# A change to a kernel

A Trainium2 kernel in raw Bass. Each change is traced through the code before it is run; then its result is given, and at the end why.

## The inputs

From the reference program:

~~~python
D_MODEL = 1024
BATCH = 1
SEQ = 256
DEPTH = 2
DEC_BATCH = 8
DEC_SEQ = 16
PAST_LEN = 128
CHUNK = 64
Q_BLOCK = 128
EPS = 1e-6
N_MOD = 6
POOL_GROUPS = 4
POOL_GDIM = 64
POOL_WIDTH = POOL_GROUPS * POOL_GDIM
POOL_WINDOWS = (2, 4, 8, 16)
POOL_HIST = max(POOL_WINDOWS) - 1
GMLP_GROUPS = 4
GMLP_GDIM = 64
GMLP_WIDTH = GMLP_GROUPS * GMLP_GDIM
GMLP_CHUNK = 128
ATT_HEADS = 4
ATT_QK_DIM = 64
ATT_V_DIM = 128
ATT_QK_WIDTH = ATT_HEADS * 2 * ATT_QK_DIM
ATT_WIDTH = ATT_HEADS * ATT_V_DIM
MIX_WIDTH = POOL_WIDTH + GMLP_WIDTH + ATT_WIDTH
IN_WIDTH = POOL_WIDTH + 2 * GMLP_WIDTH + 2 * ATT_QK_WIDTH + ATT_WIDTH
SPLIT_POINTS = (POOL_WIDTH, POOL_WIDTH + GMLP_WIDTH, POOL_WIDTH + 2 * GMLP_WIDTH,
                POOL_WIDTH + 2 * GMLP_WIDTH + ATT_QK_WIDTH,
                POOL_WIDTH + 2 * GMLP_WIDTH + 2 * ATT_QK_WIDTH)
REL_BUCKETS = 32
REL_MAX_DIST = 128
PEER_HEADS = 8
PEER_NKEYS = 128
PEER_EXPERTS = PEER_NKEYS * PEER_NKEYS
PEER_HALF = 128
PEER_TOPK = 16
def setup_inputs(seed: int = 0) -> dict:
    key = jax.random.key(seed)
    ks = jax.random.split(key, 32)
    f32 = jnp.float32
    D = D_MODEL
    def nrm(k, shape, s):
        return jax.random.normal(k, shape, f32) * s
    return {
        'x_prompt': nrm(ks[0], (BATCH, SEQ, D), 1.0),
        'x_sample': nrm(ks[1], (DEC_BATCH, DEC_SEQ, D), 1.0),
        'c_prompt': nrm(ks[2], (BATCH, D), 1.0),
        'c_sample': nrm(ks[3], (DEC_BATCH, D), 1.0),
        'cache_k': nrm(ks[4], (DEPTH, DEC_BATCH, PAST_LEN, ATT_HEADS, 2 * ATT_QK_DIM), 1.0),
        'cache_v': nrm(ks[5], (DEPTH, DEC_BATCH, PAST_LEN, ATT_HEADS, ATT_V_DIM), 1.0),
        'state_pool': nrm(ks[6], (DEPTH, DEC_BATCH, POOL_HIST, POOL_WIDTH), 1.0),
        'rel_bias': nrm(ks[7], (REL_BUCKETS, ATT_HEADS), 0.2),
        'w_ada': nrm(ks[8], (DEPTH, D, N_MOD * D), 0.5 * D ** -0.5),
        'b_ada': nrm(ks[9], (DEPTH, N_MOD * D), 0.02),
        'g_norm': 1.0 + nrm(ks[10], (DEPTH, 2, D), 0.05),
        'w_in': nrm(ks[11], (DEPTH, D, IN_WIDTH), D ** -0.5),
        'w_out': nrm(ks[12], (DEPTH, MIX_WIDTH, D), MIX_WIDTH ** -0.5),
        'w_pool': nrm(ks[13], (DEPTH, POOL_GROUPS, POOL_GDIM, POOL_GDIM), POOL_GDIM ** -0.5),
        's_pool': 1.0 + nrm(ks[14], (DEPTH, POOL_WIDTH), 0.1),
        'g_gv': 1.0 + nrm(ks[15], (DEPTH, GMLP_WIDTH), 0.05),
        'w_s': nrm(ks[16], (DEPTH, GMLP_GROUPS, GMLP_CHUNK, GMLP_CHUNK), GMLP_CHUNK ** -0.5),
        'b_s': 1.0 + nrm(ks[17], (DEPTH, GMLP_GROUPS, GMLP_CHUNK), 0.1),
        'g_qk': 1.0 + nrm(ks[18], (DEPTH, 2, ATT_QK_DIM), 0.05),
        'lam_vecs': nrm(ks[19], (DEPTH, 4, ATT_QK_DIM), 0.1),
        'g_sub': 1.0 + nrm(ks[20], (DEPTH, ATT_WIDTH), 0.05),
        'w_pq': nrm(ks[21], (DEPTH, D, PEER_HEADS * PEER_QDIM), D ** -0.5),
        'sub_keys': nrm(ks[22], (DEPTH, PEER_HEADS, 2, PEER_NKEYS, PEER_HALF), PEER_HALF ** -0.5),
        'u_tab': nrm(ks[23], (DEPTH, PEER_EXPERTS, D), D ** -0.5),
        'v_tab': nrm(ks[24], (DEPTH, PEER_EXPERTS, D), PEER_HEADS ** -0.5),
    }
def setup_inputs(seed=0):
    import zlib
    import numpy as np
    out = dict(_drawn_inputs(seed))
    spreads = {}
    factors = {'s_pool': 2.756, 'lam_vecs': 5.106, 'g_sub': 4.292, 'b_s': 3.014}
    for name, (base, spread) in spreads.items():
        noise = np.random.default_rng([zlib.crc32(name.encode()), seed]).standard_normal(out[name].shape)
        drawn = base * np.exp(spread * noise) if base else spread * noise
        out[name] = __import__('jax').numpy.asarray(drawn.astype(out[name].dtype))
    for name, factor in factors.items():
        out[name] = (out[name] * factor).astype(out[name].dtype)
    return out
~~~

## The kernel

This version passes the check below. Parts that the changes do not touch are left out, as marked.

~~~python
import math
from contextlib import ExitStack
import numpy as np
import concourse.bass as bass
from concourse import mybir
F32 = mybir.dt.float32
R32 = mybir.dt.float32r
BF16 = mybir.dt.bfloat16
U32 = mybir.dt.uint32
ALU = mybir.AluOpType
ACT = mybir.ActivationFunctionType
AX = mybir.AxisListType
DEPTH, D, P = 2, 1024, 128
SEQ, NB, NS, PAST = 256, 8, 16, 128
T = SEQ + NB * NS
TT = T // P
KD = D // P
EPS = 1e-6
HIST = 15
SEG = HIST + NS
LINE = HIST + SEQ + NB * SEG
NMOD = 6
C9 = 1 + NB
H = 4
IN_W = 2304
CHUNK = 64
NK = 256
PH, TOPK, NKEY = 8, 16, 128
# ... lines 29 to 31 left out
DIST = 512
C_ID, C_ONE, C_BLK, C_MP, C_MS, C_IOTA, C_F128, C_F16, C_SEL, C_CNT = 0, 128, 256, 384, 512, 640, 768, 896, 1024, 1033
C_N = C_CNT + 2 * LINE
Q_BADA, Q_GN, Q_SP, Q_GQK, Q_GSUB, Q_BS, Q_GGV, Q_LAM = 0, 48, 64, 66, 68, 72, 328, 584
Q_N = Q_LAM + 256
UR = 4
PAIR = 2
NTILE = NKEY
PRE = 24
POST = 8
GT = 64
NG = T // GT
# ... lines 44 to 57 stand in the diff
    with ctx:
        here = [(nc.sbuf_base + 63) // 64 * 64]
        def at(name, shape, off, dt=F32):
            return nc.alloc_sbuf_tensor_at(name, [P] + shape, dt, offset=off)
        def own(name, shape, dt=F32):
            size = int(np.prod(shape)) * (2 if dt == BF16 else 4)
            t = at(name, shape, here[0], dt)
            here[0] += (size + 31) // 32 * 32
            return t
        def both(name, shape, off):
            return at(name, shape, off), at(name + "_lo", shape, off, R32)
        cst = own("cst", [C_N])
        par = [own(f"par{l}", [Q_N]) for l in range(DEPTH)]
        xT = own("xT", [KD, T])
        HH = here[0]
        hh = own("hh", [KD, T], R32)
        HT = here[0]
        hT = own("hT", [KD, T])
        hl = at("hl", [KD, T], HT, R32)
        mods = [own(f"mods{l}", [NMOD * KD, C9]) for l in range(DEPTH)]
        IT = here[0]
# ... lines 79 to 81 left out
        lam = own("lam", [4 + 128])
        zero = own("zero", [T], BF16)
        st = own("st", [160])
        resid = own("resid", [NB * NS])
        A0 = here[0]
        B0 = A0 + 65536 + TT * H * NK * 4
        win, win_lo = both("win", [KD, IN_W], A0)
# ... lines 89 to 91 left out
        bias = at("bias", [TT, H, NK], A0 + 65536)
# ... lines 93 to 105 left out
        qkT = at("qkT", [2 * H, T], B0)
        who = [at(f"who{s}", [KD, P], B0 + s * 4096, R32) for s in range(2)]
        qpad = at("qpad", [H, NB, 2 * NS], B0 + 12288)
        whz = [at(f"whz{s}", [KD, 256], B0 + 12288 + s * 8192, R32) for s in range(2)]
        zaE = at("zaE", [2, LINE], B0 + 28672)
        zuT = at("zuT", [2, T], B0 + 32832)
        zv = at("zv", [TT, 256], B0 + 35904)
        vtok = at("vtok", [TT, 512], B0 + 38976)
        W1 = B0 + 45120
        sq = at("sq", [KD, T], W1)
        s2 = at("s2", [2, LINE], W1)
        s4 = at("s4", [2, LINE], W1 + 4160)
# ... lines 118 to 124 stand in the diff
        rs2 = at("rs2", [H * P], W1 + 16384 + 4096)
        wsT = at("wsT", [2, H, P], W1 + 22528)
        wpl = at("wpl", [2, 64], W1 + 26624)
        assert W1 + 27136 <= nc.sbuf_usable_end, (W1 + 27136, nc.sbuf_usable_end)
        sc = at("sc", [TT, 2 * PH, NKEY], B0)
        pick = [at(f"pick{t}", [3, P], B0 + t * 8192) for t in range(TT)]
        cand = at("cand", [PH, TOPK, TOPK], B0 + 24576)
        oh = [at(f"oh{s}", [TOK, 1 + GP, P], B0 + 24576 + s * 4096, BF16) for s in range(2)]
        gP = [at(f"gP{n}", [T], B0 + 32768 + n * 1536) for n in range(GP)]
        gR = at("gR", [T], B0 + 32768 + GP * 1536, BF16)
        eq = at("eq", [PH, TOPK, TOPK], B0 + 32768)
# ... lines 136 to 153 left out
        ps = ctx.enter_context(nc.psum_tensor("ps", [P, 8, 512], F32))
        line_d = nc.dram_tensor("bias_line", (H, DIST), F32, kind="Internal").ap()
        bias_d = nc.dram_tensor("bias_scratch", (P, TT, H, NK), F32, kind="Internal").ap()
        act_d = nc.dram_tensor("act_scratch", (NTILE, P, T), F32, kind="Internal").ap()
# ... lines 158 to 162 left out
        ld_const, ld_x, ld_small, ld_attn, ld_wout, ld_bias, st_line, st_bias, st_out = (
            sem(n) for n in ("ld_const", "ld_x", "ld_small", "ld_attn", "ld_wout", "ld_bias", "st_line", "st_bias", "st_out"))
# ... lines 165 to 172 left out
        w_hi, w_lo, w_used, h_hi, h_lo, y_hi, y_lo = (sem(n) for n in ("w_hi", "w_lo", "w_used", "h_hi", "h_lo", "y_hi", "y_lo"))
        sq_done, ss_pe, ms_done, rt_done, h_done, x_done = (
            sem(n) for n in ("sq_done", "ss_pe", "ms_done", "rt_done", "h_done", "x_done"))
        z_pe, z_ev, hist_zero, qpad_zero = sem("z_pe"), sem("z_ev"), sem("hist_zero"), sem("qpad_zero")
        qksq, qkss, qkms, qkrt, qk_done = (sem(n) for n in ("qksq", "qkss", "qkms", "qkrt", "qk_done"))
        pool_d, pool_pe, pool_ev = sem("pool_d"), sem("pool_pe"), sem("pool_ev")
        ws_done, vms_done, vrt_done, vn_done, gm_pe, gm_done = (
            sem(n) for n in ("ws_done", "vms_done", "vrt_done", "vn_done", "gm_pe", "gm_done"))
        lamdot, lamexp, qpad_done = sem("lamdot"), sem("lamexp"), sem("qpad_done")
        lg_pe, mx_done, exp_done, a_done, tr_pe, tr_ev, pv_pe = (
            sem(n) for n in ("lg_pe", "mx_done", "exp_done", "a_done", "tr_pe", "tr_ev", "pv_pe"))
        osq, oss, oms, ort, o_done, wo_pe = (sem(n) for n in ("osq", "oss", "oms", "ort", "o_done", "wo_pe"))
# ... lines 185 to 194 left out
            def step(ins, s):
                ins.then_inc(s, 1)
                count[s.name] = count.get(s.name, 0) + 1
                eng.wait_ge(s, count[s.name])
# ... lines 199 to 204 left out
        def _(sp):
            for dst, src in ((cT, a["cT"]), (cst, a["cst"]), (par[0], a["par"][0]), (par[1], a["par"][1])):
                sp.dma_start(dst[:], src).then_inc(ld_const, 16)
# ... lines 208 to 220 left out
            for l in range(DEPTH):
# ... lines 222 to 227 left out
                sp.dma_start(wsT[:], a["wsT"][l]).then_inc(ld_small, 16)
                sp.dma_start(wpl[:], a["wpool"][l]).then_inc(ld_small, 16)
                for c in range(2):
                    sp.dma_start(line8[c][:, :, 0:HIST], a["spT"][l, :, c]).then_inc(ld_small, 16)
                sp.wait_ge(z_pe, ZN * L)
                sp.wait_ge(st_bias, 16)
                sp.dma_start(bias[:], bias_d).then_inc(ld_attn, 16)
                sp.dma_start(ckT[:], a["ckT"][l]).then_inc(ld_attn, 16)
                sp.dma_start(cv[:], a["cv"][l]).then_inc(ld_attn, 16)
                sp.dma_start(wout[:], a["wout"][l]).then_inc(ld_wout, 16)
                sp.wait_ge(z_ev, ZN * L)
                for t in range(TT):
                    sp.dma_start(o["v_out"][l, t], vtok[:, t, :]).then_inc(st_out, 16)
                for c in range(2):
                    sp.dma_start(o["pool_p"][l, c], zaE[:, c, SEQ:SEQ + HIST]).then_inc(st_out, 16)
                    sp.dma_start(o["pool_s"][l, c], line8[c][:, :, NS:SEG]).then_inc(st_out, 16)
                sp.wait_ge(qk_done, 2 * L)
                sp.dma_start(o["k_out"][l], qkT[:, H:2 * H, :]).then_inc(st_out, 16)
                sp.wait_ge(vn_done, L)
                sp.dma_start(o["gv"][l], zv[:, TT - 1, :]).then_inc(st_out, 16)
                sp.wait_ge(pv_pe, TT * L)
# ... lines 249 to 255 left out
                sp.wait_ge(st_out, 16 * 9 * L)
# ... lines 257 to 279 left out
            sp.dma_start(o["y"], xT[:]).then_inc(st_out, 16)
            sp.wait_ge(st_out, 16 * (DEPTH * 9 + 1))
        @block.gpsimd
        def _(g):
            sub = nc.gpsimd.tensor_tensor
            g.memset(zero[:], 0.0).then_inc(zero_done, 1)
            g.memset(brev[:, 0, :, P:NK], NEG).then_inc(bias_init, 1)
            g.memset(brev[:, 2, :, P:NK], NEG).then_inc(bias_init, 1)
            for l in range(DEPTH):
# ... lines 289 to 293 left out
                g.memset(zaE[:, :, 0:HIST], 0.0).then_inc(hist_zero, 1)
                def low_h(n):
                    for k in range(KD):
                        g.wait_ge(h_hi, KD * n + k + 1)
                        sub(hl[:, k], hT[:, k], hh[:, k].bitcast(F32), ALU.subtract).then_inc(h_lo, 1)
                def low(n, raw, lo, hi):
                    g.wait_ge(w_hi, WG * l + n + 1)
                    sub(lo, raw, hi.bitcast(F32), ALU.subtract).then_inc(w_lo, 1)
# ... lines 302 to 305 left out
                g.wait_ge(z_pe, ZN * L)
                g.memset(qpad[:], 0.0).then_inc(qpad_zero, 1)
# ... lines 308 to 317 left out
                with g.Fori(0, NTILE // UR) as i:
                    for s in range(UR):
                        g.wait_ge(u_hi, UR * i + (s + ub + 1))
                        sub(uring[s][1][:], uring[s][0][:], uhi[s % 2][:].bitcast(F32), ALU.subtract).then_inc(u_lo, 1)
                with g.Fori(0, NTILE // UR) as i:
                    for s in range(UR):
                        g.wait_ge(v_hi, UR * i + (s + ub + 1))
                        sub(vring[s][1][:], vring[s][0][:], vhi[s % 2][:].bitcast(F32), ALU.subtract).then_inc(v_lo, 1)
        @block.scalar
        def _(act):
            step = counted(act)
            def copy(dst, src, **k):
                return act.activation(dst, src, ACT.Copy, **k)
# ... lines 331 to 338 left out
            def toeplitz(q0, nq, t, k0, nk, first):
                src = bass.AP(line_d.tensor, DIST // 2 + first - (nq - 1), [[1, nq], [DIST, H], [1, nk]])
                act.dma_start(brev[q0:q0 + nq, t, :, k0:k0 + nk], src).then_inc(ld_bias, 16)
# ... lines 342 to 346 left out
            for x in range(2 * DEPTH * NMOD):
# ... lines 348 to 350 left out
                copy(mpart[x % 2][:], ps[:, 2 + x % 2, :]).then_inc(adm_ev, 1)
# ... lines 352 to 354 left out
            def square(n, k):
                if n:
                    act.wait_ge(x_done, KD * n + k + 1 - KD)
                act.activation(sq[:, k, :], xT[:, k, :], ACT.Square).then_inc(sq_done, 1)
            def root(n):
                act.wait_ge(ms_done, n + 1)
                act.activation(rs[:, 0, :], rs[:, 0, :], ACT.Sqrt).then_inc(rt_done, 1)
            def high_h(n):
                for k in range(KD):
                    act.wait_ge(h_done, KD * n + k + 1)
                    copy(hh[:, k], hT[:, k]).then_inc(h_hi, 1)
            for l in range(DEPTH):
                L = l + 1
                def high(n, dst, src):
                    if WG * l + n >= 2:
                        act.wait_ge(w_used, WG * l + n - 1)
                        act.wait_ge(w_lo, WG * l + n - 1)
                    copy(dst, src).then_inc(w_hi, 1)
                def high_in(n):
# ... lines 374 to 376 left out
                    high(n, whz[n % 2][:, :, 0:w], win[:, :, c:c + w])
                if l == 0:
                    act.wait_ge(ld_x, 16)
                    act.wait_ge(ada_tr, 2 * DEPTH * NMOD)
                for k in range(KD):
                    if k == KD // 2:
                        high_in(0)
                    square(2 * l, k)
                root(2 * l)
# ... lines 386 to 440 stand in the diff
                    if n == 2:
                        act.wait_ge(o_done, TT * L)
                        for h in range(H):
                            copy(hh[:, 4 + h], hT[:, 4 + h]).then_inc(y_hi, 1)
                    high(W_OUT + n, who[n % 2][:], wout[:, :, n * P:(n + 1) * P])
                    if n >= 3:
                        square(2 * l + 1, n - 3)
                def high_pq(n):
                    act.wait_ge(ld_wpq[n // PH], 16 * (2 - n // PH) * L)
                    high(W_PQ + n, uhi[n % 2][:], wpq[n // PH][0][:, :, n % PH * P:(n % PH + 1) * P])
                def scores_out(u):
                    act.wait_ge(sc_pe, 2 * PH * l + u + 1)
                    copy(sc[:, :, u, :], ps[:, 4 + u % 2, 0:T].rearrange("p (t k) -> p t k", t=TT)).then_inc(sc_ev, 1)
# ... lines 454 to 459 left out
                for u in range(2 * PH):
# ... lines 461 to 463 left out
                    copy(q2[u % 2][:], ps[:, u % 2, 0:T]).then_inc(q2_ev, 1)
# ... lines 465 to 470 left out
                def high_u(i, s):
                    act.wait_ge(ld_u[s % UR], 16 * i + (16 * (s // UR) + 16 * (NTILE // UR) * l + 16))
                    if isinstance(i, int) and UR * i + s < 2:
                        act.wait_ge(w_used, WG * L)
                        act.wait_ge(w_lo, WG * L)
# ... lines 476 to 478 left out
                    copy(uhi[s % 2][:], uring[s % UR][0][:]).then_inc(u_hi, 1)
                def gelu(i, s, first=False):
# ... lines 481 to 484 left out
                    if s % 2:
                        act.wait_ge(gelu_done, UR * i + (s + ub + 1))
                        dst = act_d[bass.ds(UR * i + (s - 1), PAIR)].rearrange("i j t -> j i t")
                        act.dma_start(dst, aout[s // 2][:]).then_inc(st_a[s // 2], 16)
                def softmax(t):
                    act.wait_ge(tvs_done, TT * l + t + 1)
                    act.activation(tv[:], tv[:], ACT.Exp).then_inc(texp_done, 1)
# ... lines 492 to 507 left out
                def store_gates(n, at):
                    src = gst[n % 2][:, bass.ds(at, NKEY // PIECES), :]
                    act.dma_start(gate_d[n, :, bass.ds(at, NKEY // PIECES), :], src).then_inc(st_g[n % 2], 16)
                for n in range(NG):
# ... lines 512 to 515 left out
                    with act.Fori(first, first + PIECES) as i:
                        for s in range(UR):
# ... lines 518 to 520 left out
                            src = ps[:, 2 + s % 2, :].rearrange("p (t i) -> p i t", t=TOK)
                            copy(stage[:, :, bass.ds(UR * TOK * i + TOK * (s - PRE - TPG * n), TOK)], src).then_inc(g_ev, 1)
# ... lines 523 to 528 left out
                def high_v(i, s):
# ... lines 530 to 536 left out
                    copy(vhi[s % 2][:], vring[s % UR][0][:]).then_inc(v_hi, 1)
                def high_w(i, s, first=False):
# ... lines 539 to 541 left out
                    copy(wvhi[s % 2][:], wv[s % 2][0][:]).then_inc(wv_hi, 1)
# ... lines 543 to 573 left out
        def _(dve):
            step = counted(dve)
            chain = dve_chain
            tt, ts, stt, red = nc.vector.tensor_tensor, nc.vector.tensor_scalar, nc.vector.scalar_tensor_tensor, nc.vector.tensor_reduce
# ... lines 578 to 595 left out
            def low(c, w, n):
                dve.wait_ge(y_hi, n)
                tt(hl[:, c:c + w], hT[:, c:c + w], hh[:, c:c + w].bitcast(F32), ALU.subtract).then_inc(y_lo, 1)
# ... lines 599 to 631 left out
            for l in range(DEPTH):
                L = l + 1
                lam_init = 0.8 - 0.6 * math.exp(-0.3 * l)
                pl = par[l]
                norm(2 * l)
                dve.wait_ge(ld_small, 16 * 4 * L)
                for c, mc in enumerate((C_MP, C_MS)):
                    ins = tt(wsT[:, c], wsT[:, c], cst[:, mc:mc + P].unsqueeze(1).broadcast_to([P, H, P]), ALU.mult)
                step(ins, ws_done)
                lv = pl[:, Q_LAM:Q_LAM + 256].rearrange("p (a b d) -> p a b d", a=2, b=2)
                lt = lam[:, 4:132].rearrange("p (a d) -> p a d", a=2)
                step(tt(lt, lv[:, :, 0, :], lv[:, :, 1, :], ALU.mult), chain)
                step(red(lam[:, 0:2], lt, AX.X, ALU.add), lamdot)
                step(ts(pl[:, Q_GSUB:Q_GSUB + H], pl[:, Q_GSUB:Q_GSUB + H], 1.0 - lam_init, None, ALU.mult), chain)
                for g in range(2):
                    dve.wait_ge(qkss, 2 * l + g + 1)
                    step(ts(rs[:], ps[:, 4:8, 0:T], 1.0 / 64, EPS, ALU.mult, ALU.add), qkms)
                    dve.wait_ge(qkrt, 2 * l + g + 1)
# ... lines 650 to 655 stand in the diff
                step(tt(s8[:, 7:LINE], s4[:, 1, 7:LINE], s4[:, 1, 3:LINE - 4], ALU.add), chain)
                step(tt(s16[:, 15:LINE], s8[:, 15:LINE], s8[:, 7:LINE - 8], ALU.add), chain)
                cnt = cst[:, C_CNT:C_CNT + 2 * LINE].rearrange("p (c t) -> p c t", c=2)
                for c, (lo, hi) in enumerate(((s2[:, 0], s4[:, 0]), (s8[:], s16[:]))):
                    tt(s2[0:64, c, HIST:LINE], lo[0:64, HIST:LINE], cnt[0:64, c, HIST:LINE], ALU.mult)
# ... lines 661 to 667 stand in the diff
                step(red(st[:, 0:12], sg, AX.X, ALU.add), chain)
                step(ts(st[:, 0:12], st[:, 0:12], 1.0 / 64, EPS, ALU.mult, ALU.add), vms_done)
                dve.wait_ge(vrt_done, L)
# ... lines 671 to 705 stand in the diff
                    for h in range(H):
                        ins = ts(lg[:, h, :], pr[:, h, :], st[:, 24 + h:25 + h], None, ALU.mult)
                    step(ins, chain)
# ... lines 709 to 721 stand in the diff
                    dve.wait_ge(wo_pe, KD * l + k + 1)
                    residual(k, ps[:, 4 + k % 4, :], mods[l], 2 * KD)
                norm(2 * l + 1)
                iota = cst[:, C_IOTA:C_IOTA + NKEY]
                for u in range(2 * PH):
                    dve.wait_ge(sc_ev, 2 * PH * l + u + 1)
                    for part in range(2):
                        k = slice(8 * part, 8 * part + 8)
                        for t in range(TT):
                            ins = nc.vector.max(sv[:, t, u, k], sc[:, t, u, :])
# ... lines 732 to 784 left out
                def onehots(i, s, first):
                    if not first:
                        dve.wait_ge(g_pe, 2 * i + (s - 1 + gb))
                    for k in range(TOK):
                        tok = bass.ds(2 * TOK * i + (TOK * s + k), 1)
# ... lines 790 to 799 left out
                def weigh(i, s, first=False):
# ... lines 801 to 805 left out
                    tt(wo, av, gin[s][:].rearrange("p n i t -> p i n t"), ALU.mult).then_inc(wmul, 1)
                    dve.wait_ge(wv_hi, p1)
                    tt(wv[s][1][:], wv[s][0][:], wvhi[s][:].bitcast(F32), ALU.subtract).then_inc(wv_lo, 1)
# ... lines 809 to 817 left out
        def _(pe):
            mm = nc.tensor.matmul
            idn = cst[:, C_ID:C_ID + P]
            ones = cst[:, C_ONE:C_ONE + P]
# ... lines 822 to 824 left out
            mm(ps[0:H, 7, :], relb[0:BUCKETS, :], oneh[0:BUCKETS, :], start=True, stop=True).then_inc(line_pe, 1)
# ... lines 826 to 832 left out
            for n in range(DEPTH * NMOD):
# ... lines 834 to 848 left out
                if n == FLIP:
                    pe.wait_ge(ld_bias, 16 * (2 + 2 * NB))
                    pe.wait_ge(line_ev, 1)
                    for m in range(2 * TT):
                        if m >= 4:
                            pe.wait_ge(flip_ev, m - 3)
                        turn = cst[:, C_F16:C_F16 + P] if m // 2 == 2 else cst[:, C_F128:C_F128 + P]
                        src = brev[:, m // 2, m % 2 * 2:m % 2 * 2 + 2, :].rearrange("p h k -> p (h k)")
                        mm(ps[:, 4 + m % 4, :], turn, src, start=True, stop=True).then_inc(flip_pe, 1)
# ... lines 858 to 863 left out
            for l in range(DEPTH):
                L = l + 1
                if l == 0:
                    pe.wait_ge(bias_done, 1)
                    pe.wait_ge(mods_done, 4)
                for k in range(KD):
                    square_sum(2 * l, k)
                pe.wait_ge(ms_done, 2 * l + 1)
                def qk_squares(g):
                    pe.wait_ge(qksq, 2 * l + g + 1)
                    if g:
                        pe.wait_ge(qkms, 2 * l + 1)
# ... lines 876 to 929 stand in the diff
                            bank = ps[:, 4 + 2 * j + h // 2, h % 2 * NK:(h % 2 + 1) * NK]
                            if t < 2:
                                ins = mm(bank, qkT[r, h, t * P:(t + 1) * P], qkT[r, H + h, 0:NK], start=True, stop=True)
                            else:
                                for odd in range(2):
                                    for c in range(NB // 2):
                                        q = 32 * c
                                        mm(bank[q:q + 32, 0:P], qpad[r, h, 2 * c + odd, :], ckT[r, h, 2 * c + odd, :],
# ... lines 938 to 966 stand in the diff
                        elif t == 1:
                            mm(out, vtok[:, 0, v], aT[:, h, 0, :], start=True, stop=False)
                            ins = mm(out, vtok[:, 1, v], aT[:, h, 1, :], start=False, stop=True)
                        else:
                            mm(out, vtok[:, 2, v], aT[:, h, 1, :], start=True, stop=True)
                            for b in range(NB):
# ... lines 973 to 980 stand in the diff
                        if ready:
                            ready(k)
                        mm(out, high[:, k, :], hh[:, k, :], start=(k == 0), stop=False)
                        ins = mm(out, high[:, k, :], hl[:, k, :], start=False, stop=False)
                    ins.then_inc(w_used, 1)
                    pe.wait_ge(w_lo, n + 1)
                    for k in range(KD):
                        ins = mm(out, low[:, k, :], hh[:, k, :], start=False, stop=(k == KD - 1))
                    return ins
# ... lines 990 to 995 stand in the diff
                    if c >= 3:
                        square_sum(2 * l + 1, c - 3)
                for k in range(KD - 3, KD):
                    square_sum(2 * l + 1, k)
                def scores(u):
                    pe.wait_ge(q2_ev, 2 * PH * l + u + 1)
                    if u >= 2:
                        pe.wait_ge(sc_ev, 2 * PH * l + u - 1)
                    for t in range(TT):
                        ins = mm(ps[:, 4 + u % 2, t * P:(t + 1) * P], q2[u % 2][:, t * P:(t + 1) * P], skT[:, u, :], start=True, stop=True)
                    ins.then_inc(sc_pe, 1)
                def h_ready(k):
                    pe.wait_ge(h_lo, KD * (2 * l + 1) + k + 1)
                for u in range(2 * PH):
# ... lines 1010 to 1012 left out
                    split_chunks(ps[:, u % 2, 0:T], WG * l + W_PQ + u, uhi[u % 2], wpq[u // PH][1][:, :, c], None if u else h_ready).then_inc(q2_pe, 1)
# ... lines 1014 to 1122 left out
        np.repeat(A(b_s).reshape(DEPTH, 2, 2, P), 64, axis=2).transpose(0, 2, 1, 3).reshape(DEPTH, P, 2 * P),
# ... lines 1124 to 1157 left out
    ins = {n: nc.dram_tensor(f"in_{n}", v.shape, F32, kind="ExternalInput").ap() for n, v in given.items()}
# ... lines 1159 to 1172 left out
~~~

## The check

Each version is built for the chip and then run in the instruction-level simulator with its race detector on. The run must end, and the outputs must be finite and agree with the reference within bounds. A version can fail by a data race, a semaphore race, a deadlock, NaN or inf, wrong values, a read of memory that it has not written, or a refusal by the build. The simulator fills memory that was never written with NaN and refuses most reads of bytes that still belong to an earlier tile.

## Change 1, to the kernel above

~~~diff
--- before.py
+++ after.py
@@ -44,14 +44,16 @@
 TPG = (NTILE - PRE - POST) // NG
 GP = 3
 TOK = 4
-ZG = [(768 + P * n, P) for n in range(8)] + [(P * n, P) for n in range(4)] + [(512, 256), (1792, 256), (2048, 256)]
-ZU = [(g, 0) for g in range(12)] + [(g, t) for g in range(12, 15) for t in range(TT)]
+ZG = [(768 + P * n, P) for n in range(8)] + [(0, P), (P, P), (512, 256), (256, P), (384, P), (1792, 256), (2048, 256)]
+Z_GV, Z_V = 10, 13
+ZU = [(g, t) for g in range(len(ZG)) for t in range(TT if ZG[g][1] == 256 else 1)]
 ZN = len(ZU)
 WG = len(ZG) + KD + 2 * PH
 WIN_W = 256
 WIN_AT = tuple(range(768, 1792, WIN_W)) + tuple(range(0, 768, WIN_W)) + tuple(range(1792, IN_W, WIN_W))
 PIECES = TPG // UR
 FLIP = 7
+U_VMS, U_POOL, U_GM, U_LG = 13, 14, 16, 19
 SOFT = (1, 2, 4, 6)
 def build(nc, a, o):
     ctx = ExitStack()
@@ -118,7 +120,9 @@
         s8 = at("s8", [LINE], W1 + 8320)
         s16 = at("s16", [LINE], W1 + 10400)
         vsq = at("vsq", [TT, 256], W1 + 12480)
-        lg = at("lg", [2 * H, NK], W1)
+        lg2 = [at(f"lg{s}", [2 * H, NK], (W1, B0 + 28672)[s]) for s in range(2)]
+        o_sq = at("o_sq", [H * P], W1 + 22528)
+        yp = at("yp", [2, T], IT)
         pr = at("pr", [2 * H, NK], W1 + 8192)
         rs = at("rs", [H, T], W1 + 16384)
         aT = at("aT", [H, 2, P], W1 + 16384)
@@ -386,55 +390,82 @@
                 high_in(1)
                 high_h(2 * l)
                 act.wait_ge(hist_zero, L)
+                def pool_out():
+                    for c in range(2):
+                        act.wait_ge(pool_pe, 2 * l + c + 1)
+                        g = par[l][:, Q_SP + c:Q_SP + c + 1]
+                        copy(yp[:, c, 0:SEQ], ps[:, 4 + c, 0:SEQ], scale=g)
+                        src = ps[:, 4 + c, SEQ:SEQ + NB * SEG].rearrange("p (b s) -> p b s", b=NB)[:, :, HIST:SEG]
+                        copy(yp[:, c, SEQ:T].rearrange("p (b s) -> p b s", b=NB), src, scale=g).then_inc(pool_ev, 1)
                 for u, (g, t) in enumerate(ZU):
                     act.wait_ge(z_pe, ZN * l + u + 1)
                     bank = ps[:, u % 4, :]
                     if g < 8:
                         ins = copy(qkT[:, g, :], bank[:, 0:T])
-                    elif g < 10:
+                    elif g < Z_GV:
                         copy(zaE[:, g - 8, HIST:HIST + SEQ], bank[:, 0:SEQ])
                         ins = copy(line8[g - 8][:, :, HIST:SEG], bank[:, SEQ:T].rearrange("p (b s) -> p b s", b=NB))
-                    elif g < 12:
-                        ins = copy(zuT[:, g - 10, :], bank[:, 0:T])
-                    elif g == 12:
+                    elif g == Z_GV:
                         ins = copy(zv[:, t, :], bank[:, 0:256])
+                    elif g < Z_V:
+                        ins = copy(zuT[:, g - Z_GV - 1, :], bank[:, 0:T])
                     else:
-                        ins = copy(vtok[:, t, (g - 13) * 256:(g - 12) * 256], bank[:, 0:256])
+                        ins = copy(vtok[:, t, (g - Z_V) * 256:(g - Z_V + 1) * 256], bank[:, 0:256])
                     ins.then_inc(z_ev, 1)
-                    if g + 2 < len(ZG) and (g < 12 or t == TT - 1):
+                    if g + 2 < len(ZG) and (u + 1 == ZN or ZU[u + 1][0] != g):
                         high_in(g + 2)
+                    if u == 2:
+                        act.wait_ge(lamdot, L)
+                        act.activation(lam[:, 0:2], lam[:, 0:2], ACT.Exp).then_inc(lamexp, 1)
                     if u in (3, 7):
                         act.wait_ge(z_ev, ZN * l + u + 1)
                         act.activation(sq[:, u - 3:u + 1, :], qkT[:, u - 3:u + 1, :], ACT.Square).then_inc(qksq, 1)
                     if u in (8, 9):
                         act.wait_ge(qkms, 2 * l + u - 7)
                         act.activation(rs[:], rs[:], ACT.Sqrt).then_inc(qkrt, 1)
-                act.wait_ge(vms_done, L)
-                act.activation(st[:, 0:12], st[:, 0:12], ACT.Sqrt).then_inc(vrt_done, 1)
-                act.wait_ge(lamdot, L)
-                act.activation(lam[:, 0:2], lam[:, 0:2], ACT.Exp).then_inc(lamexp, 1)
-                for c in range(2):
-                    act.wait_ge(pool_pe, 2 * l + c + 1)
-                    g = par[l][:, Q_SP + c:Q_SP + c + 1]
-                    copy(hT[:, c, 0:SEQ], ps[:, c, 0:SEQ], scale=g)
-                    src = ps[:, c, SEQ:SEQ + NB * SEG].rearrange("p (b s) -> p b s", b=NB)[:, :, HIST:SEG]
-                    copy(hT[:, c, SEQ:T].rearrange("p (b s) -> p b s", b=NB), src, scale=g).then_inc(pool_ev, 1)
-                act.wait_ge(pool_ev, 2 * L)
-                act.wait_ge(gm_done, 2 * L)
-                copy(hh[:, 0:4], hT[:, 0:4]).then_inc(y_hi, 1)
-                for t in range(TT):
+                    if u == U_VMS:
+                        act.wait_ge(vms_done, L)
+                        act.activation(st[:, 0:12], st[:, 0:12], ACT.Sqrt).then_inc(vrt_done, 1)
+                    if u == U_POOL + 1:
+                        pool_out()
+                def exponentials(t):
                     n = TT * l + t + 1
                     act.wait_ge(mx_done, n)
+                    if t:
+                        act.wait_ge(a_done, n - 1)
+                    m = 32 + t % 2 * 8
                     for u in range(2 * H):
-                        ins = act.activation(pr[:, u, :], lg[:, u, :], ACT.Exp, bias=st[:, 16 + u:17 + u], accum_out=st[:, 24 + u:25 + u])
+                        ins = act.activation(pr[:, u, :], lg2[t % 2][:, u, :], ACT.Exp, bias=st[:, m + u:m + u + 1], accum_out=st[:, 24 + u:25 + u])
                     ins.then_inc(exp_done, 1)
+                def turned(t):
                     for b in range(2):
-                        act.wait_ge(tr_pe, 2 * (n - 1) + b + 1)
+                        act.wait_ge(tr_pe, 2 * (TT * l + t) + b + 1)
                         copy(aT[:, 2 * b:2 * b + 2].rearrange("p h k q -> p (h k q)"), ps[:, b, :]).then_inc(tr_ev, 1)
-                    act.wait_ge(pv_pe, n)
-                    act.activation(lg[:, 4:6, :].rearrange("p u k -> p (u k)"), ps[:, 2, :], ACT.Square).then_inc(osq, 1)
-                    act.wait_ge(oms, n)
+                def out_squares(t):
+                    act.wait_ge(pv_pe, TT * l + t + 1)
+                    if t:
+                        act.wait_ge(oss, TT * l + t)
+                    act.activation(o_sq[:], ps[:, 2 + t % 2, :], ACT.Square).then_inc(osq, 1)
+                def out_root(t):
+                    act.wait_ge(oms, TT * l + t + 1)
                     act.activation(rs2[:], rs2[:], ACT.Sqrt).then_inc(ort, 1)
+                exponentials(0)
+                act.wait_ge(z_pe, ZN * L)
+                act.wait_ge(pool_ev, 2 * L)
+                copy(hh[:, 0:2], yp[:])
+                act.wait_ge(gm_done, 2 * L)
+                copy(hh[:, 2:4], zuT[:]).then_inc(y_hi, 1)
+                turned(0)
+                exponentials(1)
+                out_squares(0)
+                turned(1)
+                exponentials(2)
+                out_root(0)
+                out_squares(1)
+                turned(2)
+                out_root(1)
+                out_squares(2)
+                out_root(2)
                 act.wait_ge(ld_wout, 16 * L)
                 act.wait_ge(st_out, 16 * 9 * L)
                 for n in range(KD):
@@ -650,6 +681,9 @@
                     step(recip(rs[:], rs[:]), chain)
                     z = qkT[:, g * H:(g + 1) * H, :]
                     step(stt(z, z, pl[:, Q_GQK + g:Q_GQK + g + 1], rs[:], ALU.mult, ALU.mult), qk_done)
+                dve.wait_ge(lamexp, L)
+                step(tt(lam[:, 2:3], lam[:, 0:1], lam[:, 1:2], ALU.subtract), chain)
+                step(ts(lam[:, 3:4], lam[:, 2:3], lam_init, -1.0, ALU.add, ALU.mult), chain)
                 dve.wait_ge(z_ev, ZN * l + 10)
                 step(tt(s2[:, :, 1:LINE], zaE[:, :, 1:LINE], zaE[:, :, 0:LINE - 1], ALU.add), chain)
                 step(tt(s4[:, :, 3:LINE], s2[:, :, 3:LINE], s2[:, :, 1:LINE - 2], ALU.add), chain)
@@ -661,7 +695,7 @@
                     ins = tt(s2[64:P, c, HIST:LINE], hi[64:P, HIST:LINE], cnt[64:P, c, HIST:LINE], ALU.mult)
                 step(ins, chain)
                 step(tt(s2[:, :, HIST:LINE], s2[:, :, HIST:LINE], zaE[:, :, HIST:LINE], ALU.subtract), pool_d)
-                dve.wait_ge(z_ev, ZN * l + 15)
+                dve.wait_ge(z_ev, ZN * l + 13)
                 zg = zv[:].rearrange("p t (g c) -> p (t g) c", g=4)
                 sg = vsq[:].rearrange("p t (g c) -> p (t g) c", g=4)
                 step(tt(sg, zg, zg, ALU.mult), chain)
@@ -671,35 +705,30 @@
                 step(recip(st[:, 0:12], st[:, 0:12]), chain)
                 step(tt(zg, zg, st[:, 0:12].unsqueeze(2).broadcast_to([P, 12, 64]), ALU.mult), chain)
                 step(tt(zv[:], zv[:], pl[:, Q_GGV:Q_GGV + 256].unsqueeze(1).broadcast_to([P, TT, 256]), ALU.mult), vn_done)
-                dve.wait_ge(lamexp, L)
-                step(tt(lam[:, 2:3], lam[:, 0:1], lam[:, 1:2], ALU.subtract), chain)
-                step(ts(lam[:, 3:4], lam[:, 2:3], lam_init, -1.0, ALU.add, ALU.mult), chain)
-                dve.wait_ge(qpad_zero, L)
-                pairs = qkT[:, 0:H, SEQ:T].rearrange("p h (c o s) -> p h c o s", o=2, s=NS)
-                for o_ in range(2):
-                    dst = qpad[:].rearrange("p h (c o) q -> p h c o q", o=2)[:, :, :, o_, NS * o_:NS * o_ + NS]
-                    ins = nc.vector.tensor_copy(dst, pairs[:, :, :, o_, :])
-                step(ins, qpad_done)
+                dve.wait_ge(z_ev, ZN * l + 15)
                 for c in range(2):
                     dve.wait_ge(gm_pe, 2 * l + c + 1)
                     bs = pl[:, Q_BS + c * P:Q_BS + (c + 1) * P]
-                    y = hT[:, 2 + c, :]
+                    y = vsq[:].rearrange("p t c -> p (t c)")[:, c * T:(c + 1) * T]
                     for w, n, src in ((slice(0, SEQ), 2, bs), (slice(SEQ, T), NB, bs[:, 0:NS])):
-                        ins = tt(y[:, w].rearrange("p (n i) -> p n i", n=n), ps[:, 2 + c, w].rearrange("p (n i) -> p n i", n=n), src.unsqueeze(1).broadcast_to([P, n, src.shape[1]]), ALU.add)
+                        ins = tt(y[:, w].rearrange("p (n i) -> p n i", n=n), ps[:, 6 + c, w].rearrange("p (n i) -> p n i", n=n), src.unsqueeze(1).broadcast_to([P, n, src.shape[1]]), ALU.add)
                     step(ins, chain)
-                    step(tt(y, y, zuT[:, c, :], ALU.mult), gm_done)
-                low(0, 4, 5 * l + 1)
-                dve.wait_ge(pool_pe, 2 * L)
-                dve.wait_ge(ld_attn, 16 * 3 * L)
-                for t in range(TT):
+                    step(tt(zuT[:, c, :], y, zuT[:, c, :], ALU.mult), gm_done)
+                def masked(t):
                     n = TT * l + t + 1
+                    lg = lg2[t % 2]
                     dve.wait_ge(lg_pe, n)
+                    if t == 2:
+                        dve.wait_ge(tr_pe, 2 * TT * l + 2)
                     for u in range(4):
                         bh = bias[:, t, u % 2 * 2:u % 2 * 2 + 2, :]
                         ins = stt(lg[:, 2 * u:2 * u + 2, :], ps[:, 4 + u, :].rearrange("p (h k) -> p h k", h=2), 0.125, bh, ALU.mult, ALU.add)
                     step(ins, chain)
-                    step(red(st[:, 16:24], lg[:], AX.X, ALU.max, negate=True), mx_done)
-                    dve.wait_ge(exp_done, n)
+                    m = 32 + t % 2 * 8
+                    step(red(st[:, m:m + 8], lg[:], AX.X, ALU.max, negate=True), mx_done)
+                def differences(t):
+                    lg = lg2[t % 2]
+                    dve.wait_ge(exp_done, TT * l + t + 1)
                     step(recip(st[:, 24:32], st[:, 24:32]), chain)
                     second = st[:, 24 + H:24 + 2 * H]
                     step(ts(second, second, lam[:, 3:4], None, ALU.mult), chain)
@@ -709,13 +738,39 @@
                     for h in range(H):
                         ins = stt(lg[:, h, :], pr[:, H + h, :], st[:, 24 + H + h:25 + H + h], lg[:, h, :], ALU.mult, ALU.add)
                     step(ins, a_done)
-                    dve.wait_ge(oss, n)
-                    step(ts(rs2[:], ps[:, 3, :], 1.0 / P, EPS, ALU.mult, ALU.add), oms)
-                    dve.wait_ge(ort, n)
+                def out_means(t):
+                    dve.wait_ge(oss, TT * l + t + 1)
+                    step(ts(rs2[:], ps[:, 4 + t, :], 1.0 / P, EPS, ALU.mult, ALU.add), oms)
+                def out_norm(t):
+                    dve.wait_ge(ort, TT * l + t + 1)
                     step(recip(rs2[:], rs2[:]), chain)
                     for h in range(H):
-                        ins = stt(hT[:, 4 + h, t * P:(t + 1) * P], ps[:, 2, h * P:(h + 1) * P], pl[:, Q_GSUB + h:Q_GSUB + h + 1], rs2[:, h * P:(h + 1) * P], ALU.mult, ALU.mult)
+                        ins = stt(hT[:, 4 + h, t * P:(t + 1) * P], ps[:, 2 + t % 2, h * P:(h + 1) * P], pl[:, Q_GSUB + h:Q_GSUB + h + 1], rs2[:, h * P:(h + 1) * P], ALU.mult, ALU.mult)
                     step(ins, o_done)
+                dve.wait_ge(pool_pe, 2 * L)
+                dve.wait_ge(ld_attn, 16 * 3 * L)
+                masked(0)
+                dve.wait_ge(y_hi, 5 * l + 1)
+                tt(hl[:, 0:2], yp[:], hh[:, 0:2].bitcast(F32), ALU.subtract)
+                step(tt(hl[:, 2:4], zuT[:], hh[:, 2:4].bitcast(F32), ALU.subtract), y_lo)
+                dve.wait_ge(qpad_zero, L)
+                pairs = qkT[:, 0:H, SEQ:T].rearrange("p h (c o s) -> p h c o s", o=2, s=NS)
+                for o_ in range(2):
+                    dst = qpad[:].rearrange("p h (c o) q -> p h c o q", o=2)[:, :, :, o_, NS * o_:NS * o_ + NS]
+                    ins = nc.vector.tensor_copy(dst, pairs[:, :, :, o_, :])
+                step(ins, qpad_done)
+                dve.wait_ge(st_out, 16 * 9 * L)
+                masked(1)
+                differences(0)
+                masked(2)
+                differences(1)
+                out_means(0)
+                differences(2)
+                out_norm(0)
+                out_means(1)
+                out_norm(1)
+                out_means(2)
+                out_norm(2)
                 for h in range(H):
                     low(4 + h, 1, 5 * l + 2 + h)
                 for k in range(KD):
@@ -876,54 +931,32 @@
                     for c in range(H):
                         ins = mm(ps[:, 4 + c, 0:T], blk, sq[:, g * H + c, :], start=True, stop=True)
                     ins.then_inc(qkss, 1)
-                for u, (g, t) in enumerate(ZU):
-                    if u >= 4:
-                        pe.wait_ge(z_ev, ZN * l + u - 3)
-                    pe.wait_ge(w_hi, WG * l + g + 1)
-                    c, w = ZG[g]
-                    tok = slice(t * P, (t + 1) * P)
-                    wh, out = whz[g % 2], ps[:, u % 4, 0:T] if g < 12 else ps[:, u % 4, 0:256]
-                    last = g < 12 or t == TT - 1
-                    for k in range(KD):
-                        if u == 0:
-                            pe.wait_ge(h_lo, 2 * KD * l + k + 1)
-                        for x in (hh, hl):
-                            f = dict(start=(k == 0 and x is hh), stop=False)
-                            if g < 12:
-                                ins = mm(out, wh[:, k, 0:w], x[:, k, :], **f)
-                            else:
-                                ins = mm(out, x[:, k, tok], wh[:, k, :], **f)
-                    if last:
-                        ins.then_inc(w_used, 1)
-                    pe.wait_ge(w_lo, WG * l + g + 1)
-                    for k in range(KD):
-                        wl = win_lo[:, k, c:c + w]
-                        if g < 12:
-                            ins = mm(out, wl, hh[:, k, :], start=False, stop=(k == KD - 1))
-                        else:
-                            ins = mm(out, hh[:, k, tok], wl, start=False, stop=(k == KD - 1))
-                    ins.then_inc(z_pe, 1)
-                    if u in (5, 8):
-                        qk_squares(u // 8)
-                pe.wait_ge(pool_d, L)
-                pe.wait_ge(z_ev, ZN * L)
-                for c in range(2):
-                    for g in range(2):
-                        r = slice(64 * g, 64 * g + 64)
-                        ins = mm(ps[r, c, 0:LINE - HIST], wpl[r, c, :], s2[r, c, HIST:LINE], start=True, stop=True)
-                    ins.then_inc(pool_pe, 1)
-                pe.wait_ge(vn_done, L)
-                pe.wait_ge(ws_done, L)
-                for c in range(2):
-                    for g in range(2):
-                        h = 2 * c + g
-                        for t in range(TT):
-                            ins = mm(ps[64 * g:64 * g + 64, 2 + c, t * P:(t + 1) * P], zv[:, t, h * 64:(h + 1) * 64], wsT[:, int(t == 2), h, :], start=True, stop=True)
-                    ins.then_inc(gm_pe, 1)
+                def pool_maps():
+                    pe.wait_ge(pool_d, L)
+                    pe.wait_ge(qkms, 2 * L)
+                    for c in range(2):
+                        for g in range(2):
+                            r = slice(64 * g, 64 * g + 64)
+                            ins = mm(ps[r, 4 + c, 0:LINE - HIST], wpl[r, c, :], s2[r, c, HIST:LINE], start=True, stop=True)
+                        ins.then_inc(pool_pe, 1)
+                def gmlp_maps():
+                    pe.wait_ge(vn_done, L)
+                    pe.wait_ge(ws_done, L)
+                    for c in range(2):
+                        for g in range(2):
+                            h = 2 * c + g
+                            for t in range(TT):
+                                ins = mm(ps[64 * g:64 * g + 64, 6 + c, t * P:(t + 1) * P], zv[:, t, h * 64:(h + 1) * 64], wsT[:, int(t == 2), h, :], start=True, stop=True)
+                        ins.then_inc(gm_pe, 1)
                 def logits(t):
                     n = TT * l + t + 1
+                    if t == 0:
+                        pe.wait_ge(qk_done, 2 * L)
                     if t:
                         pe.wait_ge(mx_done, n - 1)
+                    if t == 2:
+                        pe.wait_ge(qpad_done, L)
+                        pe.wait_ge(ld_attn, 16 * 3 * L)
                     for h in range(H):
                         for j in range(2):
                             r = slice(64 * j, 64 * j + 64)
@@ -938,29 +971,59 @@
                                            start=(odd == 0), stop=(odd == 1), tile_position=(64 * j, q))
                                 ins = mm(bank[:, P:NK], qkT[r, h, SEQ:T], qkT[r, H + h, SEQ:T], start=True, stop=True)
                     ins.then_inc(lg_pe, 1)
-                pe.wait_ge(qk_done, 2 * L)
-                logits(0)
-                pe.wait_ge(qpad_done, L)
-                pe.wait_ge(ld_attn, 16 * 3 * L)
-                for t in range(TT):
-                    n = TT * l + t + 1
-                    if t + 1 < TT:
-                        logits(t + 1)
-                    pe.wait_ge(a_done, n)
-                    if t == 0:
+                for u, (g, t) in enumerate(ZU):
+                    if u >= 4:
+                        pe.wait_ge(z_ev, ZN * l + u - 3)
+                    pe.wait_ge(w_hi, WG * l + g + 1)
+                    c, w = ZG[g]
+                    tok = slice(t * P, (t + 1) * P)
+                    wh, out = whz[g % 2], ps[:, u % 4, 0:T] if w == P else ps[:, u % 4, 0:256]
+                    last = w == P or t == TT - 1
+                    for k in range(KD):
+                        if u == 0:
+                            pe.wait_ge(h_lo, 2 * KD * l + k + 1)
+                        for x in (hh, hl):
+                            f = dict(start=(k == 0 and x is hh), stop=False)
+                            if w == P:
+                                ins = mm(out, wh[:, k, 0:w], x[:, k, :], **f)
+                            else:
+                                ins = mm(out, x[:, k, tok], wh[:, k, :], **f)
+                    if last:
+                        ins.then_inc(w_used, 1)
+                    pe.wait_ge(w_lo, WG * l + g + 1)
+                    for k in range(KD):
+                        wl = win_lo[:, k, c:c + w]
+                        if w == P:
+                            ins = mm(out, wl, hh[:, k, :], start=False, stop=(k == KD - 1))
+                        else:
+                            ins = mm(out, hh[:, k, tok], wl, start=False, stop=(k == KD - 1))
+                    ins.then_inc(z_pe, 1)
+                    if u in (5, 8):
+                        qk_squares(u // 8)
+                    if u == U_POOL:
+                        pool_maps()
+                    if u == U_GM:
+                        gmlp_maps()
+                    if u == U_LG:
                         pe.wait_ge(pool_ev, 2 * L)
                         pe.wait_ge(gm_done, 2 * L)
+                        logits(0)
+                def turn(t):
+                    pe.wait_ge(a_done, TT * l + t + 1)
+                    if t:
+                        pe.wait_ge(tr_ev, 2 * (TT * l + t))
                     for b in range(2):
                         for h in range(2):
                             for kb in range(2):
                                 c = 2 * h + kb
-                                ins = nc.tensor.transpose(ps[:, b, c * P:(c + 1) * P], lg[:, 2 * b + h, kb * P:(kb + 1) * P], idn)
+                                ins = nc.tensor.transpose(ps[:, b, c * P:(c + 1) * P], lg2[t % 2][:, 2 * b + h, kb * P:(kb + 1) * P], idn)
                         ins.then_inc(tr_pe, 1)
-                    pe.wait_ge(tr_ev, 2 * n)
-                    if t:
-                        pe.wait_ge(o_done, n - 1)
+                def values(t):
+                    pe.wait_ge(tr_ev, 2 * (TT * l + t + 1))
+                    if t == 2:
+                        pe.wait_ge(o_done, TT * l + 1)
                     for h in range(H):
-                        out = ps[:, 2, h * P:(h + 1) * P]
+                        out = ps[:, 2 + t % 2, h * P:(h + 1) * P]
                         v = slice(h * P, (h + 1) * P)
                         if t == 0:
                             ins = mm(out, vtok[:, 0, v], aT[:, h, 0, :], start=True, stop=True)
@@ -973,8 +1036,22 @@
                                 q = slice(NS * b, NS * b + NS)
                                 ins = mm(out[:, q], cv[:, b, v], aT[:, h, 0, q], start=False, stop=True, skip_group_check=True)
                     ins.then_inc(pv_pe, 1)
-                    pe.wait_ge(osq, n)
-                    mm(ps[:, 3, :], ones, lg[:, 4:6, :].rearrange("p u k -> p (u k)"), start=True, stop=True).then_inc(oss, 1)
+                def out_sums(t):
+                    pe.wait_ge(osq, TT * l + t + 1)
+                    pe.wait_ge(mx_done, TT * L)
+                    mm(ps[:, 4 + t, :], ones, o_sq[:], start=True, stop=True).then_inc(oss, 1)
+                pe.wait_ge(z_ev, ZN * L)
+                logits(1)
+                logits(2)
+                turn(0)
+                values(0)
+                turn(1)
+                out_sums(0)
+                values(1)
+                turn(2)
+                out_sums(1)
+                values(2)
+                out_sums(2)
                 def split_chunks(out, n, high, low, ready=None):
                     pe.wait_ge(w_hi, n + 1)
                     for k in range(KD):
@@ -990,6 +1067,8 @@
                 def y_ready(k):
                     pe.wait_ge(y_lo, 5 * l + 1 + max(k - 3, 0))
                 for c in range(KD):
+                    if c < 3:
+                        pe.wait_ge(oms, TT * l + c + 1)
                     if c >= 4:
                         pe.wait_ge(x_done, 2 * KD * l + c - 3)
                     split_chunks(ps[:, 4 + c % 4, 0:T], WG * l + W_OUT + c, who[c % 2], wout_lo[:, :, c * P:(c + 1) * P], None if c else y_ready).then_inc(wo_pe, 1)
~~~

### Trace

**Step 1. The hunks.**
- Constants: ZG reordered; Z_GV=10, Z_V=13; ZU derived by width; U_VMS, U_POOL, U_GM and U_LG added.
- Layout: `lg2[0]` at W1, `lg2[1]` at B0+28672, `o_sq` at W1+22528, `yp` at IT.
- ACT: lamexp, the vms root and pool evacuation (banks 4, 5) move into the z loop; attention splits into functions, with maxima in st 32..47.
- DVE: lambda earlier; gm reads banks 6, 7 through vsq into zuT; low part of y by `step(..., y_lo)`; attention reordered.
- PE: pool, gmlp and logits(0) in the z loop; values in banks 2+t%2, sums in banks 4+t; `oms` waits before w_out.

**Step 2. Group indices.** ZG holds 8+2+1+2+2 = 15 groups. u=0..9 are g0..9; u=10..12 are g10 (gv); u=13, 14 are zu; u=15..17 and 18..20 are v. ZN=21. DVE `z_ev, ZN * l + 10` covers zaE, `+ 13` covers zv and `+ 15` covers zuT. vtok columns `(g - Z_V) * 256` give 0 and 256. `ZU[u + 1][0] != g` issues high_in once per group, at its last trip; u=20 short-circuits. Arrival of the win columns is waited for in left-out lines, so it stays unjudged.

**Step 3. Can the z loop deadlock?**
- ACT u=2 waits lamdot, which DVE gives before any z wait, after norm and ld_small; DVE's rms of qk already sat behind these.
- ACT u=8, 9 wait qkms, met by PE's squares after u=5 and u=8; those need qksq from ACT u=3 and u=7.
- ACT u=13 waits vms_done. DVE gets there with z_ev 13 (ACT u=12) and z_ev 10, with lamexp already given.
- PE u=14 waits pool_d and qkms 2L, both independent of ACT past u=9.
- ACT u=15 waits pool_pe, which follows PE u=14.
- PE u=16 waits vn_done, which follows vrt_done from ACT u=13.
- PE u=19 waits pool_ev (ACT u=15) and gm_done (DVE, needing z_ev 15 and gm_pe). No cycle.

**Step 4. PSUM in the loop.** z uses banks 0..3. Pool writes 4 and 5 after `pe.wait_ge(qkms, 2 * L)`, so DVE has read the qk sums there. gmlp writes 6 and 7 after vn_done, later on DVE than qkms. logits(0) covers 4..7 only after pool_ev 2L and gm_done 2L, the last readers of all four. 504 pool columns fit a 512-column bank.

**Step 5. SBUF aliases, first half.** With LINE=519, s2 occupies W1..+4152 and s4 ends at +8312. `lg2[0]` occupies W1..+8192. PE reads s2 until pool_pe; `dve.wait_ge(pool_pe, 2 * L)` precedes masked(0). pr (W1+8192..16384) covers vsq; DVE finished its y there before masked(0), and ACT writes pr after mx_done. vsq viewed flat is 768 floats, exactly two rows of T.

**Step 6. `lg2[1]`.** B0+28672..36864 covers zaE, zuT and the first 960 bytes of zv. Readers: SP's pool stores, ACT's zuT copy, DVE's hl subtraction and PE's gmlp. Before masked(1), DVE waits y_hi, qpad_done, gm_pe (earlier) and `dve.wait_ge(st_out, 16 * 9 * L)`. SP's nine stores are 3+2+2+1+1, and none depends on masked(1). The gv store reads zv's third tile, beyond the overlap.

**Step 7. The y_lo counter.** Does the new `step(..., y_lo)` count correctly? The printed helper adds one per step call, while `low` increments y_lo four times uncounted. In layer 1 the helper waits for 2 while y_lo is already 5: the wait is empty. What needs it? Nothing on DVE reads hl next. The read of zuT must finish before masked(1) overwrites it, and `step(ins, qpad_done)` lies between; the Trainium skill's PSUM page makes the VectorE queue strict FIFO, so that later completion covers the subtraction. PE uses its own `5 * l + 1`, i.e. 6 in layer 1. The old increments reached DVE through PE's y_lo waits and wo_pe. Empty but harmless.

**Step 8. hh and hl.** ACT's `copy(hh[:, 0:2], yp[:])` comes after `act.wait_ge(z_pe, ZN * L)`, so PE no longer reads hh or hl for z. The DVE hl write follows y_hi, incremented by the second copy on the same FIFO. y_hi stays at 1+4 per layer.

**Step 9. Attention order, run by hand for l=0.** masked(0) gives mx 1; exponentials(0) gives exp 1; y_hi follows, then y_lo, then qpad_done. PE logits(1) needs mx 1; masked(1) gives mx 2; logits(2) has mx 2 and qpad_done. differences(0) gives a 1; turn(0) gives tr 2; turned(0), values(0). exponentials(1) has a 1; masked(2) has tr 2, so `lg2[0]` is free; mx 3. differences(1) gives a 2; out_squares(0) has pv 1; turn(1). exponentials(2) has a 2; out_sums(0) has osq 1 and mx 3; out_means(0), out_root(0), differences(2), out_norm(0). values(1) gives pv 2 and turn(2) follows a 3; out_squares(1) has oss 1, feeding out_sums(1). values(2) needs tr_ev 6 and o_done 1. The last trip closes likewise.

**Step 10. Reuse inside attention.** turned(1) overwrites aT after out_squares(0) waited pv_pe 1; turned(2) follows pv_pe 2. turn(t) waits tr_ev before banks 0 and 1. values(2) reuses bank 2 after o_done 1. Sums in 4..6 follow mx_done 3, the last logits read. o_sq waits oss between tiles and overlies wsT, whose PE reads precede pv_pe. rs2 is rewritten by DVE only after its own out_norm. pr and st 24..31 are guarded by a_done.

**Step 11. w_out.** Bank 4+c for c<3 waits `oms`; bank 7 was last read before mx_done 3, already waited by PE. y_ready(7) waits y_lo 5, after every out_norm, so banks 2 and 3 are free when square_sum runs.

**Step 12. Unseen.** What lies at IT under yp's 3072 bytes, other users of st 32..47, and SP's loads after pv_pe beside o_sq are in left-out lines. gpsimd's qpad memset waits z_pe ZN*L, past all whz reads by PE.

**Step 13. Weighing.** The one miscount, y_lo, leaves only a redundant wait. The riskiest new access is masked(1) over zaE and zuT, closed by `dve.wait_ge(st_out, 16 * 9 * L)` with y_hi and qpad_done. The forecast is a pass; the remaining doubt is yp's place at IT.

Verdict before the run: it passes the check (chance of passing: 77 in 100).

### Result

The version passed the check.

## Why change 1 passed

A near version failed with a data race:

~~~text
RaceCondition: Single-core race (core 0)
WRITE(lg0_104) without proper synchronization with prior op READ(lg0_104) which is PE instruction #920, but this WRITE is only synchronized with PE instructions through #919.
Prior Instruction I-8070 :  PE Matmult wait:S[a_done]>=1 out=[dt.float32@ps_set:[[4096, 128], [1, 128]]] in=[dt.float32@cst_49_set:[[2071, 128], [1, 128]], dt.float32@lg0_104_set:[[2048, 128], [1, 128]]] start_tensor_calc=True stop_tensor_calc=True is_transpose=True tile_size=(128, 128) tile_position=(0, 0) 
[cut]
~~~

From that version to this one:

~~~diff
--- before.py
+++ after.py
@@ -719,4 +719,6 @@
                     lg = lg2[t % 2]
                     dve.wait_ge(lg_pe, n)
+                    if t == 2:
+                        dve.wait_ge(tr_pe, 2 * TT * l + 2)
                     for u in range(4):
                         bh = bias[:, t, u % 2 * 2:u % 2 * 2 + 2, :]
~~~

`lg2[t % 2]` gives tiles 0 and 2 the same buffer, and the new DVE order issues `masked(2)` right after `differences(0)`. DVE writes tile 0's result into that buffer and increments `a_done`; PE's `turn(0)` then reads it by transposes, while `masked(2)` rewrites it. The line `dve.wait_ge(tr_pe, 2 * TT * l + 2)` orders this: each `turn` increments `tr_pe` twice, so the value is reached when both transpose groups of `turn(0)` in layer l are complete.

The near version lacks only the two lines of `if t == 2`. There `masked(2)` waits just for `lg_pe`, raised by `logits(2)`, and PE issues `logits(2)` before `turn(0)`. So DVE is ordered with PE up to the end of `logits(2)`, likely #919. The message names exactly that: the unsynchronized read of `lg0_104` is #920, a transpose with `wait:S[a_done]>=1`, that is `turn(0)`'s first, and the write is known only "through #919". The rule comes from the message: a write needs an ordering with the earlier read by another engine. The architecture page agrees that engines synchronize only through semaphores. In the kernel before the change one buffer served, and `dve.wait_ge(oss, n)`, met only after that tile's transposes on PE, ordered each tile's reads before the next tile's writes.

On a chip. No chip run of this version is shown, and a pass in the simulator leaves that open.

The trace in hindsight. Step 9 decided it: "masked(2) has tr 2, so `lg2[0]` is free" names the wait whose removal fails. Recounted, `turn(0)` of layer l raises `tr_pe` to 6l + 2, the awaited value. Step 13 ranked `masked(1)` over zaE and zuT as riskiest, while the near version broke at `masked(2)`. Step 11 placed `square_sum` in banks 2 and 3, whose lines are left out, so that was a guess. The pass settles, for the checker, `yp` at IT, the st 32..47 columns, and step 7's `y_lo` wait, which is indeed empty in layer 1 (2 awaited, 5 already there).

To carry over. When a change alternates two buffers and pulls a later tile's write ahead, check that the writer waits for the other engine's last read of that slot's previous tile; a wait on an increment issued before that read on the reader's queue does not cover it.
